# A change to a kernel

A Trainium2 kernel in raw Bass. Each change is traced through the code before it is run; then its result is given, and at the end why.

## The inputs

From the reference program:

~~~python
D_MODEL = 1024
BATCH = 1
SEQ = 1024
DEPTH = 2
HEAD_DIM = 64
A_HEADS = 4
A_QK = 2 * HEAD_DIM
A_V = 2 * HEAD_DIM
A_WIDTH = A_HEADS * A_V
B_HEADS = 8
B_DIM = HEAD_DIM
B_WIDTH = B_HEADS * B_DIM
DILATED_BRANCHES = ((128, 1), (512, 4), (2048, 16))
ATTN_BLOCK = 128
EVEN_IN = 2 * A_HEADS * A_QK + A_WIDTH + 3 * B_WIDTH
C_HEADS = 4
C_DK = D_MODEL // 2 // C_HEADS
C_DV = D_MODEL // C_HEADS
C_GATE_RANK = 16
C_TAU = 16.0
C_CHUNK = 64
ODD_IN = 2 * C_HEADS * C_DK + 2 * C_HEADS * C_DV + C_GATE_RANK
FFN_HIDDEN = -(-8 * D_MODEL // (3 * 256)) * 256
N_EVEN = (DEPTH + 1) // 2
N_ODD = DEPTH // 2
EPS = 1e-6
kernel_name = "hybrid_diffattn_dilated_gla_block"
f32 = jnp.float32
_drawn_inputs = setup_inputs
def setup_inputs(seed: int = 0) -> dict:
    key = jax.random.key(seed)
    ks = jax.random.split(key, 20)
    def w(k, shape, fan_in, gain=1.0):
        return jax.random.normal(k, shape, f32) * (gain * fan_in ** -0.5)
    return {
        "x": jax.random.normal(ks[0], (BATCH, SEQ, D_MODEL), f32),
        "c": jax.random.normal(ks[1], (BATCH, D_MODEL), f32),
        "ada_w": w(ks[2], (DEPTH, D_MODEL, 6 * D_MODEL), D_MODEL, 0.5),
        "ada_b": 0.01 * jax.random.normal(ks[3], (DEPTH, 6 * D_MODEL), f32),
        "norm_g": 1.0 + 0.02 * jax.random.normal(ks[4], (DEPTH, 4, D_MODEL), f32),
        "ev_w_in": w(ks[5], (N_EVEN, D_MODEL, EVEN_IN), D_MODEL),
        "ev_lambda": 0.1 * jax.random.normal(ks[6], (N_EVEN, 4, HEAD_DIM), f32),
        "ev_subln_g": 1.0 + 0.02 * jax.random.normal(ks[7], (N_EVEN, A_V), f32),
        "ev_w_out": w(ks[8], (N_EVEN, A_WIDTH + B_WIDTH, D_MODEL), A_WIDTH + B_WIDTH),
        "od_w_in": w(ks[9], (N_ODD, D_MODEL, ODD_IN), D_MODEL),
        "od_w_g2": w(ks[10], (N_ODD, C_GATE_RANK, C_HEADS * C_DK), C_GATE_RANK),
        "od_b_g2": 0.1 * jax.random.normal(ks[11], (N_ODD, C_HEADS * C_DK), f32),
        "od_head_g": 1.0 + 0.02 * jax.random.normal(ks[12], (N_ODD, C_DV), f32),
        "od_w_out": w(ks[13], (N_ODD, C_HEADS * C_DV, D_MODEL), C_HEADS * C_DV),
        "ffn_w_gate": w(ks[14], (DEPTH, D_MODEL, FFN_HIDDEN), D_MODEL),
        "ffn_w_up": w(ks[15], (DEPTH, D_MODEL, FFN_HIDDEN), D_MODEL),
        "ffn_w_down": w(ks[16], (DEPTH, FFN_HIDDEN, D_MODEL), FFN_HIDDEN),
    }
def setup_inputs(seed=0):
    import zlib
    import numpy as np
    out = dict(_drawn_inputs(seed))
    spreads = {}
    factors = {}
    for name, (base, spread) in spreads.items():
        noise = np.random.default_rng([zlib.crc32(name.encode()), seed]).standard_normal(out[name].shape)
        drawn = base * np.exp(spread * noise) if base else spread * noise
        out[name] = __import__('jax').numpy.asarray(drawn.astype(out[name].dtype))
    for name, factor in factors.items():
        out[name] = (out[name] * factor).astype(out[name].dtype)
    return out
~~~

## The kernel

This version passes the check below. Parts that the changes do not touch are left out, as marked.

~~~python
from contextlib import ExitStack
import math
import numpy as np
import concourse.bass as bass
from concourse import mybir
D = 1024
S = 1024
P = 128
KB = D // P
HALF = S // 2
A_HEADS, B_HEADS, HEAD_DIM = 4, 8, 64
C_HEADS, C_DK, C_DV, C_RANK, C_TAU = 4, 128, 256, 16, 16.0
FFN = 2816
FB = FFN // P
# ... lines 15 to 23 left out
PACK_FFN = [PACK_OUT[0] + KB, PACK_OUT[1] + KB]
PACK_UNITS = PACK_FFN[1] + FFN_UNITS
USE_IN, USE_OUT, USE_FFN = [0, 0], [0, 0], [0, 0]
USE_OUT[0] = 2 * NIN[0]
USE_FFN[0] = USE_OUT[0] + 2 * KB
USE_IN[1] = USE_FFN[0] + 2 * FFN_UNITS
USE_OUT[1] = USE_IN[1] + 2 * NIN[1]
USE_FFN[1] = USE_OUT[1] + 2 * KB
PAIRS_IN, PAIRS_OUT = 12, KB // 2
T_IN = [0, 2 * PAIRS_IN + 2 * PAIRS_OUT + 2 * FB]
T_OUT = [T_IN[0] + 2 * PAIRS_IN, T_IN[1] + 2 * PAIRS_IN]
T_FFN = [T_OUT[0] + 2 * PAIRS_OUT, T_OUT[1] + 2 * PAIRS_OUT]
def trunk_kernel(nc, xT, cT, weights, ada_w, ada_bT, norm_gT, lam_p, subln_g, w_g2, b_g2, head_g,
                 identity, distance, causal_bias, dilated_bias, level_masks, outT):
    f32, f32r, u8 = mybir.dt.float32, mybir.dt.float32r, mybir.dt.uint8
    ALU, ACT, AX = mybir.AluOpType, mybir.ActivationFunctionType, mybir.AxisListType
    ctx = ExitStack()
    with ctx:
        def sb(name, shape, dt=f32):
            return ctx.enter_context(nc.sbuf_tensor(name, shape, dt))
        def sem(name):
            return ctx.enter_context(nc.semaphore(name))
        proj = nc.dram_tensor("proj", [24, P, S], f32, kind="Internal").ap()
        x = sb("x", [P, KB, S])
        h_hi = sb("h_hi", [P, KB, HALF], f32r)
        h_lo = sb("h_lo", [P, KB, HALF], f32r)
        w_raw = sb("w_raw", [P, 2, 1024])
        w_hi = sb("w_hi", [P, 2, 1024], f32r)
        w_lo = sb("w_lo", [P, 2, 1024], f32r)
        a_hi = sb("a_hi", [P, 2, HALF], f32r)
        a_lo = sb("a_lo", [P, 2, HALF], f32r)
        ybuf = sb("ybuf", [P, 8 * HALF])
        arena = sb("arena", [P, 20736])
        glr = sb("glr", [P, S])
        rinv = sb("rinv", [P, 3, HALF])
        ident = sb("ident", [P, P])
        mean_w = sb("mean_w", [P, P])
        ones = sb("ones", [P, P])
        masks = sb("masks", [P, 8, P], u8)
        wg2 = sb("wg2", [P, P])
        bg2 = sb("bg2", [P, 1])
        cs = sb("cs", [P, KB])
        ada_b = sb("ada_b", [P, 96])
        mod = sb("mod", [P, 96])
        ng = sb("ng", [P, 64])
        gain = sb("gain", [P, 64])
        small = sb("small", [P, 128])
# ... lines 71 to 82 stand in the diff
        q_dup = arena[:, 8192:10240].rearrange("p (c t) -> p c t", c=2)
        k_dup = arena[:, 10240:12288].rearrange("p (c t) -> p c t", c=2)
        hf, lf = (t[:, :, :].rearrange("p k t -> p (k t)") for t in (h_hi, h_lo))
        wf, wg = (t[:, :, :].rearrange("p k t -> p (k t)") for t in (w_hi, w_lo))
# ... lines 87 to 95 left out
        bias = arena[:, 18432:20480].rearrange("p (c k) -> p c k", c=2)
# ... lines 97 to 117 left out
        eps_c = small[:, 78:79]
        sub_g = small[:, 79:80]
# ... lines 120 to 126 stand in the diff
        free0, free1 = sem("bank0_free"), sem("bank1_free")
        exp_g = sem("exp_gate_done")
        st_done = sem("proj_stored")
        ah_done, al_done = sem("a_hi_done"), sem("a_lo_done")
        dn_done, dn_ev0, dn_ev1 = sem("down_done"), sem("down_read_act"), sem("down_read_dve")
        xn_done, hh_done, hl_done = sem("xn_done"), sem("h_hi_done"), sem("h_lo_done")
        sq_done, ssum_done, mean_done = sem("square_done"), sem("square_summed"), sem("mean_done")
        root_done, rinv_done, x_upd = sem("root_done"), sem("rinv_done"), sem("x_updated")
        ada_full = [sem("ada_full0"), sem("ada_full1")]
        ada_used, acc_done, ada_mm, mod_done = sem("ada_used"), sem("ada_summed"), sem("ada_mm"), sem("mod_done")
        cs_done, setup_done, lam_dot, lam_exp = sem("silu_c_done"), sem("setup_done"), sem("lam_dot"), sem("lam_exp")
        glr_mm, glr_done = sem("gate_rank_mm"), sem("gate_rank_done")
# ... lines 139 to 145 left out
        ta_done, ta_free = sem("turned_a"), sem("turned_a_read")
        td_done, td_free = sem("turned_d"), sem("turned_d_read")
# ... lines 148 to 153 left out
        g_vt, g_vtr, g_kt, g_ktr = sem("g_v_turned"), sem("g_v_copied"), sem("g_k_turned"), sem("g_k_copied")
        g_o, g_or, g_u, g_st = sem("g_out"), sem("g_out_read"), sem("g_update"), sem("g_state")
        g_root, g_on, g_silu, g_ot, g_yt = sem("g_root"), sem("g_normed"), sem("g_silu_r"), sem("g_out_turned"), sem("g_y")
        waited = sem("wait_carried")
        block = ctx.enter_context(nc.Block())
# ... lines 159 to 173 stand in the diff
            return USE_IN[layer] + half * NIN[layer]
        def ffn_base(layer, half):
            return USE_FFN[layer] + half * FFN_UNITS
        def dn_idx(layer, half):
            return 2 * layer + half
        LANE = [8, 14]
# ... lines 180 to 192 left out
        def _(sp):
            sp.sem_inc(st_done, 16)
            sp.dma_start(cs[:, :], cT).then_inc(s_const, 16)
            sp.dma_start(ada_b[:, :], ada_bT).then_inc(s_const, 16)
            sp.dma_start(ng[:, :], norm_gT).then_inc(s_const, 16)
            sp.dma_start(ident[:, :], identity).then_inc(s_const, 16)
# ... lines 199 to 210 stand in the diff
            def unit(pack, use, s):
                sp.wait_ge(lo_done, use + 1)
                src = weights[pack] if isinstance(pack, int) else weights[bass.ds(pack, 1)].rearrange("u p n -> (u p) n")
                sp.dma_start(w_raw[:, s, :], src).then_inc(raw_full[s], 16)
# ... lines 215 to 270 left out
            def gated():
# ... lines 272 to 274 left out
                with sp.Fori(0, C_HEADS) as h:
                    def row(i, n=1):
                        return proj[bass.ds(i, n)].rearrange("u p n -> p u n")
                    sp.wait_ge(g_yt, 4 * h + 1)
                    sp.dma_start(wg2[0:C_RANK, :], w_g2[bass.ds(h, 1)].rearrange("u p n -> (u p) n")).then_inc(g_w, 16)
                    sp.dma_start(bg2[:, :], b_g2[bass.ds(h, 1)].rearrange("u p n -> (u p) n")).then_inc(g_w, 16)
                    sp.dma_start(gq, proj[bass.ds(h, 1)].rearrange("u p n -> (u p) n")).then_inc(g_qk, 16)
                    sp.dma_start(gk, proj[bass.ds(4 + h, 1)].rearrange("u p n -> (u p) n")).then_inc(g_qk, 16)
# ... lines 283 to 290 stand in the diff
                if layer == 0:
                    attention()
# ... lines 293 to 296 left out
                for half in range(2):
                    use = ffn_base(layer, half)
# ... lines 299 to 330 left out
                    lo(2 * i + s, s)
        @block.tensor
# ... lines 333 to 353 stand in the diff
                if n:
# ... lines 355 to 367 stand in the diff
                before = (lambda t: LANE[0] * b + t) if kind == 0 else (lambda t: LANE[0] * 4 + LANE[1] * (b - 4) + t)
                def turn_v():
                    pe.wait_ge(v_full, 16 * b + 16)
                    for lane in range(2):
                        pe.wait_ge((ta_free, td_free)[lane], before(0) + 1)
# ... lines 373 to 425 left out
            def attention():
# ... lines 427 to 432 left out
                pe.wait_ge(ta_free, 4 * sum(LANE) + 1)
                pe.wait_ge(td_free, 4 * sum(LANE) + 1)
            def gated():
# ... lines 436 to 441 stand in the diff
                    for n in range(2):
                        mm = pe.matmul(bank(n), wg2[:, :], glr[:, n * 512:(n + 1) * 512], start=True, stop=True)
                    mm.then_inc(g_z, 1)
# ... lines 445 to 495 left out
                pe.wait_ge(g_yt, 4 * C_HEADS + 1)
            def down(layer, half):
                use, d = ffn_base(layer, half) + 2 * FB, dn_idx(layer, half)
                tiles = T_FFN[layer] + FB * (half + 1)
                pe.wait_ge(free0, tiles + 1)
# ... lines 501 to 511 stand in the diff
                with pe.Fori(1, FB // 2 - 1) as i:
                    for s in range(2):
                        row(i, s, False, False)
                row(FB // 2 - 1, 0, False, False)
                row(FB // 2 - 1, 1, False, True)
                pe.wait_ge(dn_ev0, 4 * (d + 1))
                pe.wait_ge(dn_ev1, 4 * (d + 1))
# ... lines 519 to 554 stand in the diff
                a.sem_inc(count, 1)
            def hi_at(base, i, s):
                slot = (base + s) % 2
# ... lines 558 to 609 stand in the diff
                    if last:
                        return
                    a.wait_ge(qk_full, 128 * b + 128)
                    c = n // 2
                    dst, src = ((q_split, q_dup), (k_high, k_dup))[n % 2]
# ... lines 615 to 663 left out
            def gated():
                with a.Fori(0, C_HEADS) as h:
# ... lines 666 to 698 left out
                    a.activation(ms, ms, ACT.Sqrt, bias=eps_c, scale=1.0 / C_DV).then_inc(g_root, 1)
                    a.wait_ge(g_r, 16 * h + 16)
                    a.activation(gvr[:, :, :], gvr[:, :, :], ACT.Silu).then_inc(g_silu, 1)
            a.wait_ge(s_const, 128)
            a.activation(cs[:, :], cs[:, :], ACT.Silu).then_inc(cs_done, 1)
# ... lines 704 to 785 stand in the diff
                    .then_inc(xn_done, 1)
# ... lines 787 to 810 stand in the diff
            def ada_acc_at(g):
                if isinstance(g, int):
                    return ada_acc[:, g, :]
# ... lines 814 to 827 left out
            def project(layer, half):
                base, tiles = in_base(layer, half), T_IN[layer] + PAIRS_IN * half
                st = PAIRS_IN * (2 * layer + half)
                ada0 = [[8, 20], [32, 44]][layer][half]
# ... lines 832 to 849 stand in the diff
                v.drain()
# ... lines 851 to 940 left out
            def gated():
# ... lines 942 to 945 left out
                with v.Fori(0, C_HEADS) as h:
# ... lines 947 to 1005 left out
                    for b in range(2):
                        for n in range(2):
                            v.wait_ge(g_ot, 4 * h + 2 * b + n + 1)
                            dst = yT[:, bass.ds(2 * h + b, 1), n * 512:(n + 1) * 512].rearrange("p u t -> p (u t)")
                            v.scalar_tensor_tensor(dst, bank(2 * b + n), hg[:, b:b + 1], gvr[:, b, n * 512:(n + 1) * 512],
                                                   ALU.mult, ALU.mult).then_inc(g_yt, 1)
            junk = arena[:, 20480:20608]
            v.memset(mean_w[:, :], 1.0 / D)
# ... lines 1014 to 1023 stand in the diff
            v.drain().then_inc(lam_dot, 1)
            v.wait_ge(lam_exp, 1)
            v.tensor_tensor(neglam, lam2[:, 1:2], lam2[:, 0:1], ALU.subtract)
# ... lines 1027 to 1046 stand in the diff
                else:
# ... lines 1048 to 1076 stand in the diff
                    for u in range(FB):
                        v.wait_ge(ah_done, FB * d + u + 1)
                        v.tensor_tensor(a_lo[:, u % 2, :], act[:, u, :], a_hi[:, u % 2, :].bitcast(f32), ALU.subtract)\
                            .then_inc(al_done, 1)
                        if ahead and u % 2 == 0 and u < 16:
                            xn(nl, nk, nh, u // 2)
                        if ahead and u % 2 and 3 < u < 20:
                            h_low(h_job(nl, nk, nh), (u - 5) // 2, y3[:, (u - 5) // 2, :])
# ... lines 1085 to 1094 stand in the diff
    from concourse.bass_utils import run_bass_kernel_spmd
    f = np.float32
    x, c, ada_w, ada_b, norm_g = (np.asarray(t) for t in (x, c, ada_w, ada_b, norm_g))
    ffn = [np.asarray(t) for t in (ffn_w_gate, ffn_w_up, ffn_w_down)]
# ... lines 1099 to 1103 left out
    for layer, (w_in, w_out) in enumerate(((ev_w_in, ev_w_out), (od_w_in, od_w_out))):
# ... lines 1105 to 1110 left out
        at = PACK_FFN[layer]
# ... lines 1112 to 1139 left out
    args = [nc.dram_tensor(k, a.shape, mybir.dt.from_np(a.dtype), kind="ExternalInput").ap() for k, a in arrays.items()]
# ... lines 1141 to 1144 left out
~~~

## The check

Each version is built for the chip and then run in the instruction-level simulator with its race detector on. The run must end, and the outputs must be finite and agree with the reference within bounds. A version can fail by a data race, a semaphore race, a deadlock, NaN or inf, wrong values, a read of memory that it has not written, or a refusal by the build. The simulator fills memory that was never written with NaN and refuses most reads of bytes that still belong to an earlier tile.

## Change 1, to the kernel above

~~~diff
--- before.py
+++ after.py
@@ -71,12 +71,15 @@
         ps = ctx.enter_context(nc.psum_tensor("ps", [P, 4096], f32))
         def bank(b, n=512):
             return ps[:, b * 512:b * 512 + n]
-        lamv = ybuf[:, 0:256]
         y3 = ybuf[:, :].rearrange("p (k t) -> p k t", k=KB)
         yT = arena[:, 0:8192].rearrange("p (k t) -> p k t", k=KB)
         act = arena[:, 0:FB * HALF].rearrange("p (k t) -> p k t", k=FB)
-        silu_g = arena[:, FB * HALF:FB * HALF + HALF]
+        exp_buf = [arena[:, 11264:11776], arena[:, 19968:20480]]
         sq = arena[:, 11776:15872].rearrange("p (k t) -> p k t", k=KB)
+        y_out1 = arena[:, 15872:19968].rearrange("p (k t) -> p k t", k=KB)
+        ada_first = arena[:, 0:16384].rearrange("p (g u n) -> p g u n", g=2, u=KB)
+        acc_first = arena[:, 16384:18432].rearrange("p (g n) -> p g n", g=2)
+        lamv, mask_f = arena[:, 18432:18688], arena[:, 18688:19712]
         stage = arena[:, 0:1024].rearrange("p (s t) -> p s t", s=2)
         ada_raw = arena[:, 1024:3072].rearrange("p (s n) -> p s n", s=2)
         ada_acc = arena[:, 3072:6144].rearrange("p (g n) -> p g n", g=3)
@@ -120,7 +123,8 @@
         hg = small[:, 80:82]
         eblast = small[:, 82:90]
         r1 = small[:, 90:92]
-        s_const, s_x = sem("consts_loaded"), sem("x_loaded")
+        s_const, s_x = sem("consts_loaded"), [sem("x_loaded0"), sem("x_loaded1")]
+        ada_big = [sem(f"ada_first{i}") for i in range(4)]
         raw_full = [sem("raw_full0"), sem("raw_full1")]
         hi_done, lo_done = sem("w_hi_done"), sem("w_lo_done")
         unit_used = sem("unit_used")
@@ -159,15 +163,23 @@
         def h_job(layer, kind, half):
             return 6 * layer + 2 * kind + half
         def stat_job(layer, kind, half):
-            order = {(0, 0): 0, (0, 1): 1, (1, 0): 2, (2, 0): 3, (1, 1): 4, (2, 1): 5,
-                     (3, 0): 6, (4, 0): 7, (3, 1): 8}
-            if (layer, kind, half) == (1, 0, 0):
-                return 7
-            if layer == 0:
-                return order[(kind, half)]
-            return 9 + {(0, 1): 0, (1, 0): 1, (2, 0): 2, (1, 1): 3, (2, 1): 4, (3, 0): 5, (3, 1): 6}[(kind, half)]
+            return {(0, 0): 7, (0, 1): 9, (1, 0): 10, (2, 0): 11, (1, 1): 12, (2, 1): 13, (3, 0): 14, (3, 1): 15}[(kind, half)] \
+                if layer else \
+                {(0, 0): 0, (0, 1): 1, (1, 0): 2, (2, 0): 3, (1, 1): 4, (2, 1): 5, (3, 0): 6, (3, 1): 8}[(kind, half)]
+        def hosted(layer, phase, half):
+            if phase == "in" and half == 0:
+                return (((0, 3, 1), y3) if layer else None), (layer, 0, 1)
+            if phase == "out" and half == 1:
+                return ((layer, 1, 0), y3), (layer, 2, 0)
+            if phase == "ffn" and half == 0:
+                return ((layer, 1, 1), y_out1), (layer, 2, 1)
+            if phase == "ffn" and half == 1:
+                return ((layer, 3, 0), y3), (None if layer else (1, 0, 0))
+            return None, None
         def rinv_slot(kind, half):
             return half if kind in (0, 2) else 2
+        def fill_job(layer, kind, half):
+            return 2 * (2 * layer + (kind == 2)) + half
         def upd(layer, kind, half):
             return 4 * layer + (0 if kind == 1 else 2) + half + 1
         def in_base(layer, half):
@@ -199,12 +211,16 @@
             sp.dma_start(lamv, lam_p).then_inc(s_const, 16)
             sp.dma_start(sub_g, subln_g).then_inc(s_const, 16)
             sp.dma_start(hg, head_g).then_inc(s_const, 16)
-            sp.dma_start(ybuf[:, 1024:2048], level_masks.rearrange("p l i -> p (l i)")).then_inc(s_const, 16)
-            for half in range(2):
-                sp.dma_start(x[:, :, half * HALF:(half + 1) * HALF],
-                             xT.rearrange("(k p) t -> p k t", p=P)[:, :, half * HALF:(half + 1) * HALF]).then_inc(s_x, 16)
+            sp.dma_start(mask_f, level_masks.rearrange("p l i -> p (l i)")).then_inc(s_const, 16)
+            x_in = xT.rearrange("(k p) t -> p k t", p=P)
+            sp.dma_start(x[:, :, 0:HALF], x_in[:, :, 0:HALF]).then_inc(s_x[0], 16)
+            for g in range(2):
+                for u in range(0, KB, 4):
+                    sp.dma_start(ada_first[:, g, u:u + 4, :], ada_w[KB * g + u:KB * g + u + 4].rearrange("u p n -> p u n"))\
+                        .then_inc(ada_big[2 * g + u // 4], 16)
+            sp.dma_start(x[:, :, HALF:S], x_in[:, :, HALF:S]).then_inc(s_x[1], 16)
             def ada_pair(pair):
-                sp.wait_ge(ada_used, 2 * pair + 1)
+                sp.wait_ge(ada_used, 2 * (pair - 8) + 1)
                 for s in range(2):
                     sp.dma_start(ada_raw[:, s, :], ada_w[bass.ds(2 * pair + s, 1)] .rearrange("u p n -> (u p) n")
                                  if not isinstance(pair, int) else ada_w[2 * pair + s]).then_inc(ada_full[s], 16)
@@ -283,8 +299,7 @@
                     sp.dma_start(gvr[:, :, :], row(8 + 2 * h, 2)).then_inc(g_v, 16)
                     sp.wait_ge(g_vt, 4 * h + 4)
                     sp.dma_start(gvr[:, :, :], row(16 + 2 * h, 2)).then_inc(g_r, 16)
-            with sp.Fori(0, 8) as pair:
-                ada_pair(pair)
+            sp.wait_ge(mod_done, 1)
             for layer in range(2):
                 for half in range(2):
                     project(layer, half)
@@ -333,21 +348,46 @@
         def _(pe):
             pe.sem_inc(unit_used, 2)
             pe.sem_inc(pv_done, 1)
-            def passes(out, wsl, mh, ml, first, last):
-                s, a, b = wsl
-                pe.matmul(out, w_hi[:, s, a:b], mh, start=first, stop=False)
-                pe.matmul(out, w_hi[:, s, a:b], ml, start=False, stop=False)
-                return pe.matmul(out, w_lo[:, s, a:b], mh, start=False, stop=last)
-            def unit(use, s, b):
+            def unit(use, s, b, job=None):
+                pe.wait_ge(hi_done, use + 1)
+                for k in range(KB):
+                    w = w_hi[:, s, k * P:(k + 1) * P]
+                    if job is not None:
+                        pe.wait_ge(hl_done, KB * job + k + 1)
+                    pe.matmul(bank(b), w, h_hi[:, k, :], start=k == 0, stop=False)
+                    pe.matmul(bank(b), w, h_lo[:, k, :], start=False, stop=False)
                 pe.wait_ge(lo_done, use + 3)
                 for k in range(KB):
-                    mm = passes(bank(b), (s, k * P, (k + 1) * P), h_hi[:, k, :], h_lo[:, k, :], k == 0, k == KB - 1)
+                    mm = pe.matmul(bank(b), w_lo[:, s, k * P:(k + 1) * P], h_hi[:, k, :], start=False, stop=k == KB - 1)
                 mm.then_inc(unit_used, 1)
-            def pairs(use, tiles, n):
-                with pe.Fori(0, n) as i:
+            def two_pairs(use, tiles, i, job):
+                for j in range(2):
                     for s in range(2):
-                        pe.wait_ge((free0, free1)[s], tiles + i + 1)
-                        unit(use + 2 * i + s, (use + s) % 2, s)
+                        pe.wait_ge((free0, free1)[s], tiles + 2 * i + j)
+                        unit(use + 4 * i + 2 * j + s, (use + s) % 2, 2 * j + s, job if j == s == 0 else None)
+            def pairs(layer, phase, half, use, tiles, n, job):
+                post, pre = hosted(layer, phase, half)
+                if phase == "out":
+                    for i in range(PAIRS_OUT):
+                        for s in range(2):
+                            pe.wait_ge((free0, free1)[s], tiles + i)
+                            unit(use + 2 * i + s, (use + s) % 2, 2 * (i % 2) + s, job if i == s == 0 else None)
+                            if post and (i, s) == (0, 1):
+                                mean(*post[0])
+                            if pre and (i, s) == (PAIRS_OUT - 1, 0):
+                                mean(*pre)
+                    return
+                two_pairs(use, tiles, 0, job)
+                if post:
+                    mean(*post[0])
+                at = 1
+                if pre:
+                    two_pairs(use, tiles, 1, None)
+                    two_pairs(use, tiles, 2, None)
+                    mean(*pre)
+                    at = 3
+                with pe.Fori(at, n // 2) as i:
+                    two_pairs(use, tiles, i, None)
             def mean(layer, kind, half):
                 n = stat_job(layer, kind, half)
                 pe.wait_ge(ssum_done, n + 1)
@@ -355,13 +395,13 @@
                     pe.wait_ge(root_done, n)
                 pe.matmul(bank(7), mean_w[:, :], rinv[:, rinv_slot(kind, half), :], start=True, stop=True)\
                     .then_inc(mean_done, 1)
-            def ada_turn(n, groups):
+            def ada_turn(n, groups, acc=ada_acc):
                 pe.wait_ge(acc_done, n + 1)
                 if n:
                     pe.wait_ge(mod_done, n)
                 for g in range(groups):
                     for m in range(KB):
-                        mm = pe.matmul(bank(6)[:, g * 8 + m:g * 8 + m + 1], ada_acc[:, g, m * P:(m + 1) * P],
+                        mm = pe.matmul(bank(6)[:, g * 8 + m:g * 8 + m + 1], acc[:, g, m * P:(m + 1) * P],
                                        ones[:, 0:1], start=True, stop=True)
                 mm.then_inc(ada_mm, 1)
             def attention_block(kind, b, slot):
@@ -436,6 +476,7 @@
                 pe.wait_ge(free0, T_OUT[1] + 1)
                 pe.wait_ge(free1, T_OUT[1] + 1)
                 pe.wait_ge(glr_done, 2)
+                pe.wait_ge(mod_done, 5)
                 with pe.Fori(0, C_HEADS) as h:
                     pe.wait_ge(g_w, 32 * h + 32)
                     pe.wait_ge(g_yt, 4 * h + 1)
@@ -501,11 +542,19 @@
                 pe.wait_ge(free1, tiles + 1)
                 pe.wait_ge(root_done, [[6, 8], [14, 15]][layer][half])
                 def row(i, s, first, last):
-                    pe.wait_ge(lo_done, use + 2 * i + s + 3)
+                    u = use + 2 * i + s
+                    slot = (use + s) % 2
+                    cols = [slice(m * P, (m + 1) * P) for m in range(KB)]
+                    pe.wait_ge(hi_done, u + 1)
+                    pe.wait_ge(ah_done, FB * d + 2 * i + s + 1)
+                    for m in range(KB):
+                        pe.matmul(bank(m), w_hi[:, slot, cols[m]], a_hi[:, s, :], start=first, stop=False)
                     pe.wait_ge(al_done, FB * d + 2 * i + s + 1)
-                    slot = (use + s) % 2
                     for m in range(KB):
-                        mm = passes(bank(m), (slot, m * P, (m + 1) * P), a_hi[:, s, :], a_lo[:, s, :], first, last)
+                        pe.matmul(bank(m), w_hi[:, slot, cols[m]], a_lo[:, s, :], start=False, stop=False)
+                    pe.wait_ge(lo_done, u + 3)
+                    for m in range(KB):
+                        mm = pe.matmul(bank(m), w_lo[:, slot, cols[m]], a_hi[:, s, :], start=False, stop=last)
                     mm.then_inc(unit_used, 1)
                 row(0, 0, True, False)
                 row(0, 1, False, False)
@@ -519,36 +568,29 @@
             pe.wait_ge(s_const, 128)
             pe.wait_ge(setup_done, 1)
             mean(0, 0, 0)
-            mean(0, 0, 1)
-            ada_turn(0, 2)
+            ada_turn(0, 2, acc_first)
             for layer in range(2):
-                if layer == 1:
-                    mean(1, 0, 1)
                 for half in range(2):
-                    pe.wait_ge(hl_done, 8 * (h_job(layer, 0, half) + 1))
                     use = in_base(layer, half)
-                    pairs(use, T_IN[layer] + PAIRS_IN * half, PAIRS_IN)
+                    pairs(layer, "in", half, use, T_IN[layer] + PAIRS_IN * half, PAIRS_IN, h_job(layer, 0, half))
                     if layer == 1:
-                        unit(use + 24, (use + 24) % 2, 2)
-                        pe.matmul(bank(3)[:, 0:1], ident[:, :], ones[:, 0:1], start=True, stop=True).then_inc(glr_mm, 1)
-                        pe.wait_ge(glr_done, half + 1)
+                        if half:
+                            pe.wait_ge(glr_done, 1)
+                        unit(use + 24, (use + 24) % 2, 5)
+                        pe.matmul(bank(4)[:, 0:1], ident[:, :], ones[:, 0:1], start=True, stop=True).then_inc(glr_mm, 1)
                     ada_turn(1 + 2 * layer + half, [[3, 3], [3, 1]][layer][half])
                 if layer == 0:
                     attention()
                 else:
                     gated()
                 for half in range(2):
-                    pe.wait_ge(hl_done, 8 * (h_job(layer, 1, half) + 1))
-                    pairs(USE_OUT[layer] + KB * half, T_OUT[layer] + PAIRS_OUT * half, PAIRS_OUT)
-                    mean(layer, 1, half)
-                    mean(layer, 2, half)
+                    pairs(layer, "out", half, USE_OUT[layer] + KB * half, T_OUT[layer] + PAIRS_OUT * half, PAIRS_OUT,
+                          h_job(layer, 1, half))
                 for half in range(2):
-                    pe.wait_ge(hl_done, 8 * (h_job(layer, 2, half) + 1))
-                    pairs(ffn_base(layer, half), T_FFN[layer] + FB * half, FB)
+                    pairs(layer, "ffn", half, ffn_base(layer, half), T_FFN[layer] + FB * half, FB,
+                          h_job(layer, 2, half))
                     down(layer, half)
-                    mean(layer, 3, half)
-                    if layer == 0 and half == 0:
-                        mean(1, 0, 0)
+            mean(1, 3, 1)
         @block.scalar
         def _(a):
             for count in (free0, exp_done, ta_free, g_or):
@@ -558,52 +600,79 @@
                 a.wait_ge(raw_full[slot], 16 * ((base + s) // 2 + i) + 16)
                 a.wait_ge(unit_used, base + 2 * i + s + 1)
                 a.activation(w_hi[:, slot, :], w_raw[:, slot, :], ACT.Copy).then_inc(hi_done, 1)
-            def square(layer, kind, half):
+            def square(layer, kind, half, src):
                 n = stat_job(layer, kind, half)
                 if kind in (0, 2):
                     if layer == 0 and kind == 0:
-                        a.wait_ge(s_x, 32)
+                        a.wait_ge(s_x[half], 16)
                     else:
                         a.wait_ge(x_upd, upd(layer - (kind == 0), 3 if kind == 0 else 1, half))
                     src = x[:, :, half * HALF:(half + 1) * HALF]
+                elif kind == 3:
+                    a.wait_ge(dn_ev1, 4 * (dn_idx(layer, half) + 1))
                 else:
-                    src = y3
-                    if kind == 3:
-                        a.wait_ge(dn_ev1, 4 * (dn_idx(layer, half) + 1))
-                    else:
-                        a.wait_ge(free1, T_OUT[layer] + PAIRS_OUT * (half + 1) + 1)
-                    a.drain()
+                    a.wait_ge(free1, T_OUT[layer] + PAIRS_OUT * (half + 1) + 1)
                 if n:
                     a.wait_ge(ssum_done, n)
-                a.activation(sq[:, :, :], src, ACT.Square).then_inc(sq_done, 1)
-                a.wait_ge(mean_done, n + 1)
-                r = rinv[:, rinv_slot(kind, half), :]
-                a.activation(r, bank(7), ACT.Sqrt, bias=eps_c).then_inc(root_done, 1)
-            def modulate(layer, kind, half, k, first_unit):
-                j = h_job(layer, kind, half)
+                dst = y3 if n == 0 else sq
+                a.activation(dst[:, 0:4, :], src[:, 0:4, :], ACT.Square)
+                a.activation(dst[:, 4:8, :], src[:, 4:8, :], ACT.Square).then_inc(sq_done, 1)
+            def root(layer, kind, half):
+                a.wait_ge(mean_done, stat_job(layer, kind, half) + 1)
+                a.activation(rinv[:, rinv_slot(kind, half), :], bank(7), ACT.Sqrt, bias=eps_c).then_inc(root_done, 1)
+            def modulate(layer, kind, half, k):
                 g = 8 * (4 * layer + (0 if kind == 0 else 2)) + k
                 sh = 48 * layer + (0 if kind == 0 else 24) + k
-                aj = 2 * (2 * layer + (kind == 2)) + half
-                a.wait_ge(xn_done, 8 * aj + k + 1)
+                a.wait_ge(xn_done, 8 * fill_job(layer, kind, half) + k + 1)
+                a.activation(y3[:, k, :], y3[:, k, :], ACT.Identity, bias=mod[:, sh:sh + 1], scale=gain[:, g:g + 1])
+            def write_h(k, src, first_unit):
                 if k == 0:
+                    a.drain()
                     a.wait_ge(unit_used, first_unit + 2)
-                a.activation(y3[:, k, :], y3[:, k, :], ACT.Identity, bias=mod[:, sh:sh + 1], scale=gain[:, g:g + 1])
-                a.drain()
-                a.activation(h_hi[:, k, :], y3[:, k, :], ACT.Copy).then_inc(hh_done, 1)
+                a.activation(h_hi[:, k, :], src, ACT.Copy).then_inc(hh_done, 1)
+            def hooks(layer, phase, half):
+                post, pre = hosted(layer, phase, half)
+                at = {}
+                def put(n, f, *args):
+                    at.setdefault(n, []).append((f, args))
+                if post:
+                    put(-1, square, *post[0], post[1])
+                    put(0 if phase == "out" else 1, root, *post[0])
+                if pre:
+                    put(1 if phase == "out" else 3, square, *pre, None)
+                    put(2.5 if phase == "out" else 5, root, *pre)
+                    for k in range(KB):
+                        if phase == "in":
+                            put(6 + k // 2, modulate, *pre, k)
+                        if phase == "out":
+                            put(2.5, modulate, *pre, k)
+                return at
+            def run(at, n):
+                for f, args in at.get(n, []):
+                    f(*args)
             def project(layer, half):
                 base = in_base(layer, half)
                 st = PAIRS_IN * (2 * layer + half)
-                with a.Fori(0, PAIRS_IN) as i:
+                at = hooks(layer, "in", half)
+                def pair(i, j):
                     for s in range(2):
                         hi_at(base, i, s)
                     a.wait_ge(unit_used, base + 2 * i + 3)
                     a.wait_ge(st_done, 16 * (st + i) + 16)
-                    a.activation(stage[:, 0, :], bank(0), ACT.Copy).then_inc(free0, 1)
+                    a.activation(stage[:, 0, :], bank(2 * j), ACT.Copy).then_inc(free0, 1)
+                run(at, -1)
+                if at:
+                    for i in range(PAIRS_IN):
+                        pair(i, i % 2)
+                        run(at, i)
+                else:
+                    with a.Fori(0, PAIRS_IN // 2) as i:
+                        for j in range(2):
+                            pair(2 * i + j, j)
                 if layer == 1:
                     hi_at(base + 24, 0, 0)
                     a.wait_ge(glr_mm, half + 1)
-                    a.activation(glr[:, half * HALF:(half + 1) * HALF], bank(2), ACT.Copy)\
-                        .then_inc(glr_done, 1)
+                    a.activation(glr[:, half * HALF:(half + 1) * HALF], bank(5), ACT.Copy).then_inc(glr_done, 1)
             def attention():
                 a.wait_ge(lam_dot, 2)
                 def split(b, slot, n, last=False):
@@ -704,82 +773,96 @@
             a.wait_ge(setup_done, 1)
             a.wait_ge(lam_dot, 1)
             a.activation(lam2, lam2, ACT.Exp).then_inc(lam_exp, 1)
-            square(0, 0, 0)
-            square(0, 0, 1)
+            square(0, 0, 0, None)
+            root(0, 0, 0)
             a.wait_ge(mod_done, 1)
             for k in range(KB):
-                modulate(0, 0, 0, k, 0)
+                modulate(0, 0, 0, k)
+                a.drain()
+                write_h(k, y3[:, k, :], 0)
             for layer in range(2):
-                if layer == 1:
-                    square(1, 0, 1)
                 project(layer, 0)
                 for k in range(KB):
-                    modulate(layer, 0, 1, k, in_base(layer, 1))
+                    write_h(k, y3[:, k, :], in_base(layer, 1))
                 project(layer, 1)
                 if layer == 0:
                     attention()
+                    a.wait_ge(ta_free, 4 * sum(LANE) + 1)
+                    a.wait_ge(td_free, 4 * sum(LANE) + 1)
                 else:
                     gated()
+                    a.wait_ge(g_yt, 4 * C_HEADS + 1)
                 for half in range(2):
                     base = USE_OUT[layer] + KB * half
-                    if layer == 0:
-                        a.wait_ge(ta_free, 4 * sum(LANE) + 1)
-                        a.wait_ge(td_free, 4 * sum(LANE) + 1)
-                    else:
-                        a.wait_ge(g_yt, 4 * C_HEADS + 1)
-                    a.wait_ge(unit_used, base + 2)
                     for k in range(KB):
-                        a.activation(h_hi[:, k, :], yT[:, k, half * HALF:(half + 1) * HALF], ACT.Copy).then_inc(hh_done, 1)
+                        write_h(k, yT[:, k, half * HALF:(half + 1) * HALF], base)
+                        if k in (3, 7) and not half:
+                            hi_at(base, 0, k // 4)
+                    at = hooks(layer, "out", half)
                     if half:
-                        a.wait_ge(x_upd, upd(layer, 1, 0))
+                        hi_at(base, 0, 0)
+                        hi_at(base, 0, 1)
+                    run(at, -1)
                     for i in range(PAIRS_OUT):
+                        for s in range(2):
+                            if i:
+                                hi_at(base, i, s)
+                        run(at, i - 0.5)
+                        a.wait_ge(unit_used, base + 2 * i + 3)
+                        a.activation((y3, y_out1)[half][:, 2 * i, :], bank(2 * (i % 2)), ACT.Copy).then_inc(free0, 1)
+                        run(at, i)
+                for k in range(KB):
+                    write_h(k, y3[:, k, :], ffn_base(layer, 0))
+                for half in range(2):
+                    base, tiles, d = ffn_base(layer, half), T_FFN[layer] + FB * half, dn_idx(layer, half)
+                    def pair(i, j):
                         for s in range(2):
                             hi_at(base, i, s)
                         a.wait_ge(unit_used, base + 2 * i + 3)
-                        a.activation(y3[:, 2 * i, :], bank(0), ACT.Copy).then_inc(free0, 1)
-                    square(layer, 1, half)
-                    square(layer, 2, half)
-                for k in range(KB):
-                    modulate(layer, 2, 0, k, ffn_base(layer, 0))
-                for half in range(2):
-                    base, tiles = ffn_base(layer, half), T_FFN[layer] + FB * half
-                    with a.Fori(0, FB) as i:
-                        for s in range(2):
-                            hi_at(base, i, s)
-                        a.wait_ge(unit_used, base + 2 * i + 3)
-                        a.wait_ge(free1, tiles + i + 1)
-                        a.activation(silu_g, bank(0), ACT.Exp, scale=-1.0).then_inc(exp_g, 1)
-                    d = dn_idx(layer, half)
+                        a.wait_ge(free1, tiles + i)
+                        a.activation(exp_buf[j], bank(2 * j), ACT.Exp, scale=-1.0).then_inc(exp_g, 1)
+                    at = hooks(layer, "ffn", half)
+                    run(at, -1)
+                    for i in range(6):
+                        pair(i, i % 2)
+                        run(at, i)
+                    with a.Fori(3, FB // 2) as i:
+                        for j in range(2):
+                            pair(2 * i + j, j)
                     base += 2 * FB
                     for u in range(FB):
                         hi_at(base, u // 2, u % 2)
                         if u == 0:
                             a.wait_ge(free1, tiles + FB + 1)
                         a.activation(a_hi[:, u % 2, :], act[:, u, :], ACT.Copy).then_inc(ah_done, 1)
-                        if u % 2 and 1 < u < 18 and (layer, half) != (1, 1):
+                        if (layer, half) != (1, 1):
                             nl, nk, nh = (layer, 2, 1) if half == 0 else (1, 0, 0)
-                            modulate(nl, nk, nh, (u - 3) // 2, ffn_base(layer, half) + 2 * FB)
+                            if u % 2 == 0 and u < 16:
+                                modulate(nl, nk, nh, u // 2)
+                            if u % 2 and 2 < u < 19:
+                                a.drain()
+                                write_h((u - 3) // 2, y3[:, (u - 3) // 2, :], base)
                     a.wait_ge(unit_used, base + FB + 2)
                     if (layer, half) != (1, 1):
-                        nl, nk, nh = (layer, 2, 1) if half == 0 else (1, 0, 0)
                         a.wait_ge(hl_done, 8 * (h_job(nl, nk, nh) + 1))
                     for m in range(0, KB, 2):
                         a.activation(y3[:, m, :], bank(m), ACT.Copy).then_inc(dn_ev0, 1)
-                    square(layer, 3, half)
-                    if layer == 0 and half == 0:
-                        square(1, 0, 0)
+            square(1, 3, 1, y3)
+            root(1, 3, 1)
         @block.vector
         def _(v):
             for count in (free1, s_read[0], s_read[1], td_free, o_done, v_read, blk_done, w_done, g_st, g_yt, g_pred,
                           ada_used):
                 v.sem_inc(count, 1)
-            def rsum(layer, kind, half):
+            def sum_squares(layer, kind, half):
                 n = stat_job(layer, kind, half)
                 r = rinv[:, rinv_slot(kind, half), :]
                 v.wait_ge(sq_done, n + 1)
-                v.tensor_reduce(r, sq.rearrange("p k t -> p t k"), axis=AX.X, op=ALU.add).then_inc(ssum_done, 1)
-                v.wait_ge(root_done, n + 1)
-                v.reciprocal(r, r).then_inc(rinv_done, 1)
+                v.tensor_reduce(r, (sq if n else y3).rearrange("p k t -> p t k"), axis=AX.X, op=ALU.add).then_inc(ssum_done, 1)
+            def inverse(layer, kind, half):
+                r = rinv[:, rinv_slot(kind, half), :]
+                v.wait_ge(root_done, stat_job(layer, kind, half) + 1)
+                v.reciprocal(r, r)
                 v.drain()
             def xn(layer, kind, half, k):
                 v.tensor_tensor(y3[:, k, :], x[:, k, half * HALF:(half + 1) * HALF], rinv[:, half, :], ALU.mult)\
@@ -787,24 +870,47 @@
             def h_low(job, k, src):
                 v.wait_ge(hh_done, 8 * job + k + 1)
                 v.tensor_tensor(h_lo[:, k, :], src, h_hi[:, k, :].bitcast(f32), ALU.subtract).then_inc(hl_done, 1)
-            def fill(layer, kind, half):
+            def normed(layer, kind, half):
                 for k in range(KB):
                     xn(layer, kind, half, k)
-                    if k:
-                        h_low(h_job(layer, kind, half), k - 1, y3[:, k - 1, :])
-                h_low(h_job(layer, kind, half), KB - 1, y3[:, KB - 1, :])
-            def update(layer, kind, half):
+            def low(layer, kind, half, src):
+                for k in range(KB):
+                    h_low(h_job(layer, kind, half), k, src[:, k, :])
+            def scaled(y):
+                v.tensor_tensor(y, y, bcast_k(rinv[:, 2, :]), ALU.mult)
+            def update(layer, kind, half, y):
                 g = 8 * (4 * layer + kind)
-                v.tensor_tensor(y3, y3, bcast_k(rinv[:, 2, :]), ALU.mult)
                 v.drain()
                 for k in range(KB):
                     xs = x[:, k, half * HALF:(half + 1) * HALF]
-                    op = v.scalar_tensor_tensor(xs, y3[:, k, :], gain[:, g + k:g + k + 1], xs, ALU.mult, ALU.add)
+                    v.scalar_tensor_tensor(xs, y[:, k, :], gain[:, g + k:g + k + 1], xs, ALU.mult, ALU.add)
                 v.drain().then_inc(x_upd, 1)
+            def hooks(layer, phase, half):
+                post, pre = hosted(layer, phase, half)
+                at = {}
+                def put(n, f, *args):
+                    at.setdefault(n, []).append((f, args))
+                out = phase == "out"
+                if post:
+                    put(-1, sum_squares, *post[0])
+                    put(0 if out else 1, inverse, *post[0])
+                    put(0 if out else 1, scaled, post[1])
+                    put(1 if out else 2, update, *post[0], post[1])
+                if pre:
+                    put(2 if out else 3, sum_squares, *pre)
+                    put(2 if out else 5, inverse, *pre)
+                    if phase == "in":
+                        put(6, normed, *pre)
+                    if out:
+                        put(2, normed, *pre)
+                return at
+            def run(at, n):
+                for f, args in at.get(n, []):
+                    f(*args)
             def bcast_k(row):
                 return row.rearrange("p (u t) -> p u t", u=1).broadcast_to([P, KB, HALF])
             def ada_unit(g, k, s, pair):
-                v.wait_ge(ada_full[s], 16 * pair + 16)
+                v.wait_ge(ada_full[s], 16 * (pair - 8) + 16)
                 v.scalar_tensor_tensor(ada_acc_at(g), ada_raw[:, s, :], cs[:, k:k + 1], ada_acc_at(g),
                                        ALU.mult, ALU.add).then_inc(ada_used, 1)
                 v.drain()
@@ -832,18 +938,29 @@
                 groups = [[3, 3], [3, 1]][layer][half]
                 v.memset(ada_acc[:, 0:groups, :], 0.0)
                 v.drain()
-                def tile(i):
+                def tile(i, j):
                     v.wait_ge(unit_used, base + 2 * i + 4)
                     v.wait_ge(st_done, 16 * (st + i) + 16)
-                    v.tensor_copy(stage[:, 1, :], bank(1)).then_inc(free1, 1)
-                with v.Fori(0, groups) as g:
+                    v.tensor_copy(stage[:, 1, :], bank(2 * j + 1)).then_inc(free1, 1)
+                at = hooks(layer, "in", half)
+                def group(g):
                     for j in range(4):
                         for s in range(2):
                             ada_unit(g, 2 * j + s, s, ada0 + 4 * g + j)
-                        tile(4 * g + j)
+                        tile(4 * g + j, j % 2)
+                        if at:
+                            run(at, 4 * g + j)
+                run(at, -1)
+                if at:
+                    for g in range(groups):
+                        group(g)
+                else:
+                    with v.Fori(0, groups) as g:
+                        group(g)
                 if groups < 3:
-                    with v.Fori(4 * groups, PAIRS_IN) as i:
-                        tile(i)
+                    with v.Fori(2 * groups, PAIRS_IN // 2) as i:
+                        for j in range(2):
+                            tile(2 * i + j, j)
                 columns(1 + 2 * layer + half, ada0 // 4, groups)
             def attention():
                 v.memset(slope[:, 0:1], 1.0)
@@ -1014,10 +1131,9 @@
             v.memset(ones[:, :], 1.0)
             v.memset(wg2[:, :], 0.0)
             v.memset(eps_c, EPS)
-            v.memset(ada_acc[:, :, :], 0.0)
             v.drain().then_inc(setup_done, 1)
             v.wait_ge(s_const, 128)
-            v.tensor_copy(masks.rearrange("p l i -> p (l i)"), ybuf[:, 1024:2048])
+            v.tensor_copy(masks.rearrange("p l i -> p (l i)"), mask_f)
             for i in range(2):
                 v.tensor_tensor_reduce(out=junk[:, 64 * i:64 * i + 64], in0=lamv[:, 128 * i:128 * i + 64], in1=lamv[:, 128 * i + 64:128 * i + 128],
                                        scale=1.0, scalar=0.0, op0=ALU.mult, op1=ALU.add, accum_out=lam2[:, i:i + 1])
@@ -1027,20 +1143,25 @@
             v.drain()
             v.tensor_scalar(neglam, neglam, -LAM_INIT, None, ALU.add)
             v.drain().then_inc(lam_dot, 1)
-            rsum(0, 0, 0)
-            rsum(0, 0, 1)
             v.wait_ge(cs_done, 1)
-            with v.Fori(0, 2) as g:
-                for j in range(4):
-                    for s in range(2):
-                        ada_unit(g, 2 * j + s, s, 4 * g + j)
+            for g in range(2):
+                for k in range(KB):
+                    v.wait_ge(ada_big[2 * g + k // 4], 16)
+                    if k == 0:
+                        v.tensor_scalar(acc_first[:, g, :], ada_first[:, g, k, :], cs[:, k:k + 1], None, ALU.mult)
+                    else:
+                        v.scalar_tensor_tensor(acc_first[:, g, :], ada_first[:, g, k, :], cs[:, k:k + 1], acc_first[:, g, :],
+                                               ALU.mult, ALU.add)
+                    v.drain()
+                if g == 0:
+                    sum_squares(0, 0, 0)
             columns(0, 0, 2)
-            fill(0, 0, 0)
+            inverse(0, 0, 0)
+            normed(0, 0, 0)
+            low(0, 0, 0, y3)
             for layer in range(2):
-                if layer == 1:
-                    rsum(1, 0, 1)
                 project(layer, 0)
-                fill(layer, 0, 1)
+                low(layer, 0, 1, y3)
                 project(layer, 1)
                 if layer == 0:
                     attention()
@@ -1048,29 +1169,36 @@
                     gated()
                 for half in range(2):
                     base = USE_OUT[layer] + KB * half
-                    for k in range(KB):
-                        h_low(h_job(layer, 1, half), k, yT[:, k, half * HALF:(half + 1) * HALF])
+                    low(layer, 1, half, yT[:, :, half * HALF:(half + 1) * HALF])
+                    at = hooks(layer, "out", half)
+                    run(at, -1)
                     for i in range(PAIRS_OUT):
                         v.wait_ge(unit_used, base + 2 * i + 4)
-                        v.tensor_copy(y3[:, 2 * i + 1, :], bank(1)).then_inc(free1, 1)
-                    rsum(layer, 1, half)
-                    update(layer, 1, half)
-                    rsum(layer, 2, half)
-                fill(layer, 2, 0)
+                        v.tensor_copy((y3, y_out1)[half][:, 2 * i + 1, :], bank(2 * (i % 2) + 1)).then_inc(free1, 1)
+                        run(at, i)
+                low(layer, 2, 0, y3)
                 for half in range(2):
-                    base, tiles = ffn_base(layer, half), T_FFN[layer] + FB * half
-                    with v.Fori(0, FB) as i:
-                        v.wait_ge(exp_g, FB * dn_idx(layer, half) + i + 1)
-                        v.tensor_scalar(silu_g, silu_g, 1.0, None, ALU.add)
+                    base, tiles, d = ffn_base(layer, half), T_FFN[layer] + FB * half, dn_idx(layer, half)
+                    def pair(i, j):
+                        e = exp_buf[j]
+                        v.wait_ge(exp_g, FB * d + i + 1)
+                        v.tensor_scalar(e, e, 1.0, None, ALU.add)
                         v.drain()
-                        v.reciprocal(silu_g, silu_g)
+                        v.reciprocal(e, e)
                         v.drain()
-                        v.tensor_tensor(silu_g, bank(0), silu_g, ALU.mult).then_inc(free0, 1)
+                        v.tensor_tensor(e, bank(2 * j), e, ALU.mult).then_inc(free0, 1)
                         v.drain()
                         v.wait_ge(unit_used, base + 2 * i + 4)
-                        v.tensor_tensor(act[:, bass.ds(i, 1), :].rearrange("p u t -> p (u t)"), silu_g, bank(1), ALU.mult)\
-                            .then_inc(free1, 1)
-                    d = dn_idx(layer, half)
+                        dst = act[:, i, :] if isinstance(i, int) else act[:, bass.ds(i, 1), :].rearrange("p u t -> p (u t)")
+                        v.tensor_tensor(dst, e, bank(2 * j + 1), ALU.mult).then_inc(free1, 1)
+                    at = hooks(layer, "ffn", half)
+                    run(at, -1)
+                    for i in range(6):
+                        pair(i, i % 2)
+                        run(at, i)
+                    with v.Fori(3, FB // 2) as i:
+                        for j in range(2):
+                            pair(2 * i + j, j)
                     base += 2 * FB
                     ahead = (layer, half) != (1, 1)
                     nl, nk, nh = (layer, 2, 1) if half == 0 else (1, 0, 0)
@@ -1085,10 +1213,10 @@
                     v.wait_ge(unit_used, base + FB + 2)
                     for m in range(1, KB, 2):
                         v.tensor_copy(y3[:, m, :], bank(m)).then_inc(dn_ev1, 1)
-                    rsum(layer, 3, half)
-                    update(layer, 3, half)
-                    if layer == 0 and half == 0:
-                        rsum(1, 0, 0)
+            sum_squares(1, 3, 1)
+            inverse(1, 3, 1)
+            scaled(y3)
+            update(1, 3, 1, y3)
 def kernel(x, c, ada_w, ada_b, norm_g, ev_w_in, ev_lambda, ev_subln_g, ev_w_out, od_w_in, od_w_g2, od_b_g2,
            od_head_g, od_w_out, ffn_w_gate, ffn_w_up, ffn_w_down):
     import concourse.bacc as bacc
~~~

### Trace

1. Hunks in order.
 - Views: `lamv` and `mask_f` move to arena 18432:19712; new `exp_buf` (11264:11776, 19968:20480), `y_out1` 15872:19968, `ada_first` 0:16384, `acc_first` 16384:18432.
 - Semaphores: `s_x` becomes two, `ada_big` four.
 - `stat_job` rewritten; `hosted`, `fill_job` added.
 - SP: big first ada loads; `ada_pair` counts from pair 8; waits `mod_done` 1.
 - PE: `unit` splits hi and lo; `two_pairs` uses banks 0 to 3; means hosted inside phases; the layer 1 extra unit uses banks 5 and 4; `gated` waits `mod_done` 5; `row` split.
 - ACT: `square` and `root` separated, `square` in two halves; `modulate`/`write_h` separated; hooks.
 - DVE: `rsum` split into `sum_squares`/`inverse`; `scaled` leaves `update`; hooks; the first ada sum rewritten.

2. Do the setup views overlap? `ada_first` ends at 16384, `acc_first` at 18432, `lamv` at 18688, `mask_f` at 19712; `junk` starts at 20480. They are disjoint. `sq` (11776:15872) lies inside `ada_first`, but job 0 uses `dst = y3 if n == 0 else sq`, and `sum_squares` reads the same choice. SP's `ada_raw` loads at 1024:3072 follow `sp.wait_ge(mod_done, 1)`; ACT waits on that value before its first project. DVE's own memset comes after its reads.

3. Counts at the start: the constant loads remain eight, so 128 stands. `ada_used` begins at 1; pair 8 needs 2*0+1 = 1, and its `ada_full` wait is 16. Each `ada_big` receives one DMA of 16. `acc_first` is written by `tensor_scalar` at k = 0, so the dropped memset leaves nothing unwritten.

4. Does the job order match program order on all three engines? Layer 0: start 0; in half 0 job 1; out half 1 jobs 2, 3; ffn half 0 jobs 4, 5; ffn half 1 jobs 6, 7. Layer 1: in half 0 jobs 8, 9; out half 1 jobs 10, 11; ffn half 0 jobs 12, 13; ffn half 1 job 14; the tail 15. `down`'s root waits 6, 8, 14, 15 agree.

5. Bank rotation: tile t waits `free` >= tiles+t, with one initial credit, so tile t-2 has been read. Pair counts 12, 4 and 22 are even, so parity carries across phases. `down` waits for tiles+1 on both counters before taking all eight banks. `exp_buf[j]` is reused after `a.wait_ge(free1, tiles + i)`, which covers tile i-2. In layer 1, bank 5 waits `glr_done` 1 before its second use.

6. Could out half 1 deadlock? PE does units (0,0), (0,1), then mean of job 2. ACT has already issued square at -1; DVE sums at -1. ACT evacuates tile 0, then takes root; DVE evacuates tile 0, then inverts. At 1 DVE updates; ACT squares job 3 after `x_upd`. At 2 DVE sums, and its `inverse` needs root. ACT reaches `run(at, 2.5)` at i = 3 after both `hi_at` calls, while PE issues mean after (3,0), whose bank needs only tile 1 read. All proceed. In half 0 of "in" phases the mean follows tile 5, and the ACT root also follows pair 5.

7. Buffers between phases: `act` 0:11264, `exp_buf[0]`, `sq`, `y_out1`, `exp_buf[1]` tile the range to 20480 without overlap. `y3` is overwritten by `normed` while half 1 output goes to `y_out1`. `xn_done` order from `fill_job` gives 0, 1, 2, 3, matching. `h_hi` writes wait `unit_used` first_unit+2.

8. Is a modulated row read safely? `write_h` has `a.drain()` at k == 0; inside `down` there is an explicit `a.drain()` before each `write_h`. DVE's `h_low` waits `hh_done`. These hold.

9. The old `square` had `a.drain()` after its wait for kinds 1 and 3, because ACT wrote the even rows of `y3` itself. The new branches hold only `a.wait_ge(dn_ev1, ...)` or `a.wait_ge(free1, ...)`. Is that drain replaced? For kind 1, half 0: the evacuation into `y3` in out half 0 is followed by half 1's `write_h(0, ...)`, whose `a.drain()` precedes `run(at, -1)`. For kind 1, half 1: `write_h` for `ffn_base(layer, 0)` drains before the ffn hook. Both are covered.

10. For kind 3, half 0 of layer 0: ACT runs `a.activation(y3[:, m, :], bank(m), ACT.Copy).then_inc(dn_ev0, 1)` for m = 0, 2, 4, 6. The loop goes on to half 1: `at = hooks(...)`, `run(at, -1)`, which is `square(0, 3, 0, y3)`. It waits `dn_ev1` >= 4 and `ssum_done` >= 6, then reads `src[:, 0:4, :]` and `src[:, 4:8, :]`. No drain stands between.

11. Might either wait order ACT's own copies? `dn_ev1` is incremented by DVE's odd copies, which wait only on `unit_used`, not on `dn_ev0`. `ssum_done` 6 belongs to job 5, finished earlier. ACT never waits `dn_ev0`; only PE does, and nothing brings that back to ACT before the read. So rows 0, 2, 4 and 6 are written and then read on ACT with no semaphore or drain. The same holds for `square(0, 3, 1, y3)` at the head of `project(1, 0)`, where `run(at, -1)` precedes any `hi_at`, and for the final `square(1, 3, 1, y3)`.

12. Does FIFO issue cover this? The Trainium skill's VectorE page says a same-engine read after write is not made safe by program order, and gives a ScalarE accumulator case. It also says one intervening Vector op removed the staleness; here row 6 has the first half-square between, so real values may well come out right. That does not make an ordering, and the surrounding code drains before such reads, as in `modulate` then `a.drain()` then `write_h`.

13. DVE counterparts: `inverse` ends in `v.drain()` before `scaled` reads the odd rows; `update` starts with a drain; even rows are ordered through `sq_done`. The first half of a square carries no increment, but the second, later on the same FIFO, does.

14. Weighing: counts, banks and waits close. What remains open is the lost ACT drain before the kind 3 squares, first met in layer 0's ffn half 1. It stands on every schedule as an unordered write and read of `y3`. The forecast is a data race; the doubt is whether the detector accepts ScalarE's in-order stream for it.

Verdict before the run: it fails with a data race (chance of passing: 35 in 100).

### Result

The version failed with a data race.

~~~text
RaceCondition: Single-core race (core 0)
READ(ybuf) without proper synchronization with prior op WRITE(ybuf) which is Activation instruction #559, but this READ is only synchronized with Activation instructions through #558.
Prior Instruction I-8736 : ACT Activation wait:S[h_lo_done]>=48 out=[dt.float32@ybuf_set:[[4096, 128], [1, 512]]] in=[dt.float32@ps_set:[[4096, 128], [1, 512]], 0, 1, 0] func=ActivationFunctionType.Copy  update:S[down_read_act]++1
Current Instruction I-8742 : ACT Activation wait:S[square_summed]>=6 out=[dt.float32@arena_set+11776:[[20736, 128], [1, 2048]]] in=[dt.float32@ybuf_set:[[4096, 128], [1, 2048]], 0, 1, 0] func=ActivationFunctionType.Square 
~~~

## Trying a fix

Steps 10 and 11 found it. I-8736, waiting `h_lo_done` >= 48, is ACT's row 0 copy into `ybuf`; I-8742, waiting `square_summed` >= 6, is the first half of `square(0, 3, 0, y3)`. One drain in the `kind == 3` branch serves all four squares.

~~~diff
--- before.py
+++ after.py
@@ -611,4 +611,5 @@
                 elif kind == 3:
                     a.wait_ge(dn_ev1, 4 * (dn_idx(layer, half) + 1))
+                    a.drain()
                 else:
                     a.wait_ge(free1, T_OUT[layer] + PAIRS_OUT * (half + 1) + 1)
~~~

The drain completes ACT's copies of rows 0, 2, 4 and 6 before either half-square reads them, and `dn_ev1` covers the odd rows. `sq_done` then also orders those copies before DVE's `scaled`. No count changes and the drain waits on no other engine, so it cannot deadlock. The risk is a second fault in layer 1 or the tail, which the run had not reached; the counts and banks traced there close, so a pass is likelier. Chance of passing: 77 in 100.

The patched version passed the check.

The run confirms that `a.drain()` in the `kind == 3` branch removes the race and that no second fault shows in the check; it was not run on a chip. It cures the fault: ACT's copies now complete before the squares read them. The other kind 3 squares share the branch, but no run tested them alone.

## Why change 1 failed

The message supplies the deciding rule: the checker does not count ACT's program order as completion. The earlier kernel was protected by `a.drain()` in the else branch of `square`, which the change dropped.

The Trainium skill's VectorE page agrees that such reads need a semaphore, but it reports that one intervening DVE op removed the staleness. Another ACT instruction stands between every copied row and its read here, so harm on a chip is unclear (not run).

The trace in hindsight. Steps 9 to 11 hold and decided it: step 9 noticed the missing drain and cleared kind 1, and steps 10 and 11 followed kind 3 to its unordered read.

The result settles the doubt of step 14: the checker does not accept ScalarE's in-order stream as ordering an earlier write before a later read on the same engine. The further sites in step 11, `square(0, 3, 1, y3)` and `square(1, 3, 1, y3)`, get the same drain in the patched version, and so does `square(1, 3, 0, y3)` in layer 1's ffn half 1, which step 11 did not list; no run shows them failing.

To carry over. When a refactor drops a drain between a ScalarE write and a later ScalarE read of the same buffer, check each caller for another drain between the two, as kind 1 has here, or for a wait that covers ScalarE's own write. A count raised by another engine's share of the buffer does not cover it unless that engine was already ordered behind ScalarE's write, directly or through another engine.
